# A change to a kernel

A Trainium2 kernel in Tile for eight cores. Each change is traced through the code before it is run; then its result is given, and at the end why.

## The reference

~~~python
import math
import jax, jax.numpy as jnp
from jax import lax
import numpy as np
D_MODEL = 1024
BATCH = 1
SEQ = 1024
DEPTH = 1
N_META = 16
CONV_WIDTH = 3
D_CONV = D_MODEL
CONV_GROUPS = 16
SB_HEAD_DIM = 64
SB_HEADS = 16
D_ATTN = SB_HEADS * SB_HEAD_DIM
N_BRANCH = 2
D_IN = 3 * D_CONV + 3 * D_ATTN + N_BRANCH * D_MODEL
D_FF = 2816
Q_BLOCK = 128
RMS_EPS = 1e-6
kernel_name = "hybrid_shortconv_stickbreaking_convffn_block"
def rms_norm(x, g):
    xf = x.astype(jnp.float32)
    y = xf * lax.rsqrt(jnp.mean(xf * xf, axis=-1, keepdims=True) + RMS_EPS)
    return (y * g.astype(jnp.float32)).astype(x.dtype)
def causal_dwconv(x, w):
    k, c = w.shape
    return lax.conv_general_dilated(
        x, w.reshape(k, 1, c).astype(x.dtype),
        window_strides=(1,), padding=[(k - 1, 0)],
        dimension_numbers=("NWC", "WIO", "NWC"),
        feature_group_count=c)
def stick_breaking_attention(q, k, v):
    seq_len = q.shape[1]
    scale = 1.0 / math.sqrt(q.shape[-1])
    bounds = [(0, N_META)] + [(s, min(s + Q_BLOCK, seq_len))
                              for s in range(N_META, seq_len, Q_BLOCK)]
    outs = []
    for q0, q1 in bounds:
        qb = q[:, q0:q1]
        kb = k[:, :q1]
        vb = v[:, :q1].astype(jnp.float32)
        z = jnp.einsum("bqhd,bkhd->bhqk", qb, kb,
                       preferred_element_type=jnp.float32) * scale
        t_idx = jnp.arange(q0, q1)[:, None]
        s_idx = jnp.arange(q1)[None, :]
        causal = s_idx < t_idx
        log_beta = jax.nn.log_sigmoid(z)
        log_fail = jnp.where(causal, log_beta - z, 0.0)
        survive = lax.cumsum(log_fail, axis=3, reverse=True) - log_fail
        a = jnp.where(causal, jnp.exp(log_beta + survive), 0.0)
        o = jnp.einsum("bhqk,bkhd->bqhd", a, vb)
        outs.append(o.astype(v.dtype))
    return jnp.concatenate(outs, axis=1)
def hybrid_mixer(xn, w_in, conv_w_mix, w_proj_conv, w_proj_attn, b_gate, w_out):
    bsz, seq_len, _ = xn.shape
    h = xn @ w_in
    splits = np.cumsum([D_CONV, D_CONV, D_CONV, D_ATTN, D_ATTN, D_ATTN, D_MODEL])
    b_c, c_c, h_c, q, k, v, g_conv, g_attn = jnp.split(h, list(splits), axis=-1)
    y_conv = b_c * causal_dwconv(c_c * h_c, conv_w_mix)
    branch_conv = y_conv @ w_proj_conv
    hd = (bsz, seq_len, SB_HEADS, SB_HEAD_DIM)
    o = stick_breaking_attention(q.reshape(hd), k.reshape(hd), v.reshape(hd))
    branch_attn = o.reshape(bsz, seq_len, D_ATTN) @ w_proj_attn
    gate_conv = jax.nn.sigmoid(g_conv + b_gate[0])
    gate_attn = jax.nn.sigmoid(g_attn + b_gate[1])
    merged = gate_conv * branch_conv + gate_attn * branch_attn
    return merged @ w_out
def conv_gated_mlp(xn, w_up_gate, conv_w_ffn, w_down):
    u, g = jnp.split(xn @ w_up_gate, 2, axis=-1)
    u = causal_dwconv(u, conv_w_ffn)
    return (jax.nn.gelu(u) * g) @ w_down
def setup_float32(seed: int = 0) -> dict:
    key = jax.random.key(0)
    ks = jax.random.split(key, 16)
    f32 = jnp.float32
    def normal(k, shape, scale):
        return jax.random.normal(k, shape, f32) * scale
    def gain(k):
        return 1.0 + normal(k, (DEPTH, D_MODEL), 0.05)
    return {
        "x": normal(ks[0], (BATCH, SEQ, D_MODEL), 1.0),
        "meta_tokens": normal(ks[1], (N_META, D_MODEL), 1.0),
        "g_pre_mix": gain(ks[2]),
        "w_in": normal(ks[3], (DEPTH, D_MODEL, D_IN), D_MODEL ** -0.5),
        "conv_w_mix": normal(ks[4], (DEPTH, CONV_WIDTH, D_CONV), CONV_WIDTH ** -0.5),
        "w_proj_conv": normal(ks[5], (DEPTH, D_CONV, D_MODEL), D_CONV ** -0.5),
        "w_proj_attn": normal(ks[6], (DEPTH, D_ATTN, D_MODEL), D_ATTN ** -0.5),
        "b_gate": normal(ks[7], (DEPTH, N_BRANCH, D_MODEL), 0.02),
        "w_out": normal(ks[8], (DEPTH, D_MODEL, D_MODEL), D_MODEL ** -0.5),
        "g_post_mix": gain(ks[9]),
        "g_pre_ffn": gain(ks[10]),
        "w_up_gate": normal(ks[11], (DEPTH, D_MODEL, 2 * D_FF), D_MODEL ** -0.5),
        "conv_w_ffn": normal(ks[12], (DEPTH, CONV_WIDTH, D_FF), CONV_WIDTH ** -0.5),
        "w_down": normal(ks[13], (DEPTH, D_FF, D_MODEL), D_FF ** -0.5),
        "g_post_ffn": gain(ks[14]),
    }
def reference_float32(x, meta_tokens, g_pre_mix, w_in, conv_w_mix, w_proj_conv, w_proj_attn,
              b_gate, w_out, g_post_mix, g_pre_ffn, w_up_gate, conv_w_ffn, w_down,
              g_post_ffn):
    bsz = x.shape[0]
    meta = jnp.broadcast_to(meta_tokens[None].astype(x.dtype), (bsz, N_META, D_MODEL))
    h = jnp.concatenate([meta, x], axis=1)
    for layer in range(DEPTH):
        mix = hybrid_mixer(rms_norm(h, g_pre_mix[layer]), w_in[layer], conv_w_mix[layer],
                           w_proj_conv[layer], w_proj_attn[layer], b_gate[layer],
                           w_out[layer])
        h = h + rms_norm(mix, g_post_mix[layer])
        ffn = conv_gated_mlp(rms_norm(h, g_pre_ffn[layer]), w_up_gate[layer],
                             conv_w_ffn[layer], w_down[layer])
        h = h + rms_norm(ffn, g_post_ffn[layer])
    return h[:, N_META:, :]
_drawn_inputs = setup_float32
def setup_float32(seed=0):
    import zlib
    import numpy as np
    out = dict(_drawn_inputs(seed))
    spreads = {}
    factors = {'b_gate': 8.0}
    for name, (base, spread) in spreads.items():
        noise = np.random.default_rng([zlib.crc32(name.encode()), seed]).standard_normal(out[name].shape)
        drawn = base * np.exp(spread * noise) if base else spread * noise
        out[name] = __import__('jax').numpy.asarray(drawn.astype(out[name].dtype))
    for name, factor in factors.items():
        out[name] = (out[name] * factor).astype(out[name].dtype)
    return out
def setup_inputs():
    return {k: jnp.asarray(v).astype(jnp.bfloat16) for k, v in setup_float32(0).items()}
def reference(**inputs):
    out = reference_float32(**{k: v.astype(jnp.float32) for k, v in inputs.items()})
    return jax.tree.map(lambda v: v.astype(jnp.bfloat16), out)
~~~

## The kernel

This version passes the check below.

~~~python
from concourse import mybir
import concourse.bass as bass
from concourse.replica_groups import get_cc_xor_peer_info
bf = mybir.dt.bfloat16
f16 = mybir.dt.float16
f32 = mybir.dt.float32
AF = mybir.ActivationFunctionType
ALU = mybir.AluOpType
ET = mybir.EngineType
GROUPS = [list(range(8))]
EPS = 1e-6
ALL8 = ("core_a", "core_b", "hbm")
def input_shard_spec():
    return {
        "x": (None, ALL8, None),
        "conv_w_mix": (None, None, ALL8),
        "conv_w_ffn": (None, None, ALL8),
    }
class Filler:
    def __init__(self, *gens):
        self.gens = list(gens)
        self.done = 0
    def upto(self, cols):
        self.run(cols - self.done)
    def add(self, g):
        self.gens.append(g)
    def run(self, cols):
        while cols > 0 and self.gens:
            n = next(self.gens[0], None)
            if n is None:
                self.gens.pop(0)
            else:
                cols -= n
                self.done += n
    def drain(self):
        self.run(1 << 60)
class Part:
    def __init__(self, T, half, off, rows, gout):
        self.half, self.off, self.rows, self.gout = half, off, rows, gout
        self.ways = 128 // rows
        self.cols = 1024 // self.ways
        nm = f"{half}_{off}"
        self.hrow = T([128, self.cols], bf, "hrow" + nm)
        self.s = T([128, 3], f32, "sf" + nm)
def kernel(tc, ins, outs):
    nc = tc.nc
    with tc.sbuf_pool(name="sb", bufs=1) as sb, tc.sbuf_pool(name="wk", bufs=2) as wk, tc.psum_pool(
        name="pp", bufs=2
    ) as pp:
        with tc.manual_schedule(engines={ET.PE, ET.DVE, ET.Activation, ET.SP}):
            body(tc, nc, ins, outs[0], sb, wk, pp)
def body(tc, nc, ins, out, sb, wk, pp):
    sy, sc, ve, po, pe = nc.sync, nc.scalar, nc.vector, nc.gpsimd, nc.tensor
    SYNC = mybir.DependencyInfo(mybir.DependencyClass.Sync, mybir.DependencyReason.DATA)
    def T(shape, dt, name, tag=None):
        return sb.tile(shape, dt, name=name, tag=tag or name)
    def after(ins_, dep):
        tc.add_manual_dep(ins_.ins, dep.ins.name, SYNC, reason="load order")
    def colsT(ap):
        return ap.rearrange("(k p) n -> p k n", p=128)
    xr = T([128, 1024], bf, "xr", "s4")
    mr = T([16, 1024], bf, "mr", "s3")
    vr = T([52, 128], bf, "vr")
    po.memset(vr[:], 0.0)
    sy.dma_start(out=xr[:], in_=ins["x"][0])
    sy.dma_start(out=mr[:], in_=ins["meta_tokens"][:, :])
    sy.dma_start(out=vr[0:8, :], in_=ins["g_pre_mix"][0].rearrange("(k p) -> k p", p=128))
    pid_s = sy.partition_id()
    pid_v = ve.partition_id()
    w_in = ins["w_in"][0]
    w6 = T([128, 6, 8, 128], bf, "w6", "w6")
    wq, wk_, wv, wb, wc, wh = (w6[:, i] for i in range(6))
    def win_cols(w, off):
        return sy.dma_start(out=w, in_=colsT(w_in[:, bass.ds(pid_s * 128 + off, 128)]))
    win_cols(wq, 3072)
    win_cols(wk_, 4096)
    for r0, s in ((8, "g_post_mix"), (16, "g_pre_ffn")):
        sy.dma_start(out=vr[r0 : r0 + 8, :], in_=ins[s][0].rearrange("(k p) -> k p", p=128))
    sy.dma_start(out=vr[40:43, :], in_=ins["conv_w_mix"][0])
    for m in range(3):
        n = min(128, 352 - 128 * m)
        sy.dma_start(out=vr[43 + 3 * m : 46 + 3 * m, :n], in_=ins["conv_w_ffn"][0][:, 128 * m : 128 * m + n])
    sy.dma_start(out=vr[24:40, :], in_=ins["b_gate"][0].rearrange("b (k p) -> (b k) p", p=128))
    idb = T([128, 128], bf, "idb")
    epsc = T([128, 1], f32, "epsc")
    po.memset(epsc[:], EPS)
    po.memset(idb[:], 0.0)
    po.affine_select(
        out=idb[:], in_=idb[:], pattern=[[-1, 128]], compare_op=ALU.not_equal, fill=1.0, base=0, channel_multiplier=1
    )
    dmy = T([128, 1], f32, "dmy")
    def preload(func):
        sc.activation(out=dmy[:], in_=epsc[:], func=func)
    preload(AF.Sqrt)
    junk = T([128, 1024], bf, "junk", "s2")
    xnT = T([128, 8, 1040], bf, "xnT", "xnT")
    xo = T([128, 8, 130], bf, "xo")
    xT = T([128, 8, 130], bf, "xT")
    hall = T([128, 9, 16], bf, "hall")
    xh = T([128, 16], bf, "xh")
    xs = T([128, 1024], bf, "xs", "s0")
    ms = T([16, 1024], bf, "ms", "s1")
    ss = T([128, 4], f32, "ss")
    vec = T([128, 52], f32, "vec")
    vec1 = T([128, 8], f32, "vec1")
    sc.activation(out=junk[:, 0:512], in_=xr[:, 0:512], func=AF.Square, accum_out=ss[:, 0:1])
    ve.scalar_tensor_tensor(
        out=junk[:, 512:1024],
        in0=xr[:, 512:1024],
        scalar=1.0,
        in1=xr[:, 512:1024],
        op0=ALU.mult,
        op1=ALU.mult,
        accum_out=ss[:, 1:2],
    )
    pv1 = pp.tile([128, 8], bf, name="pv1", tag="O")
    pe.transpose(pv1[:], vr[0:8, :], idb[0:8, 0:8])
    ve.tensor_scalar(out=ss[:, 1:2], in0=ss[:, 1:2], scalar1=1.0 / 1024, scalar2=EPS, op0=ALU.mult, op1=ALU.add)
    sc.activation(out=ss[:, 2:3], in_=ss[:, 0:1], func=AF.Sqrt, scale=1.0 / 1024, bias=ss[:, 1:2])
    ve.tensor_copy(vec1[:], pv1[:])
    ve.reciprocal(out=ss[:, 2:3], in_=ss[:, 2:3])
    for h in range(2):
        c = slice(512 * h, 512 * h + 512)
        ve.tensor_scalar(out=xs[:, c], in0=xr[:, c], scalar1=ss[:, 2:3], scalar2=None, op0=ALU.mult)
    tps = []
    for g in range(2):
        tp = pp.tile([128, 4, 128], bf, name="tp", tag="A")
        tps.append(tp)
        for k in range(4):
            c = 512 * g + 128 * k
            pe.transpose(tp[:, k, :], xs[:, c : c + 128], idb[:])
    sm = T([16, 2], f32, "sm")
    sc.activation(out=junk[:16, :], in_=mr[:, :], func=AF.Square, accum_out=sm[:, 0:1])
    sc.activation(out=sm[:, 1:2], in_=sm[:, 0:1], func=AF.Sqrt, scale=1.0 / 1024, bias=epsc[:16, :])
    preload(AF.Sigmoid)
    evac = []
    for k in range(0, 8, 2):
        evac.append(
            ve.tensor_tensor(
                out=xo[:, k : k + 2, 2:130],
                in0=tps[k // 4][:, k % 4 : k % 4 + 2, :],
                in1=vec1[:, k : k + 2].unsqueeze(2).broadcast_to([128, 2, 128]),
                op=ALU.mult,
            )
        )
    ve.reciprocal(out=sm[:, 1:2], in_=sm[:, 1:2])
    ve.tensor_scalar(out=ms[:], in0=mr[:], scalar1=sm[:, 1:2], scalar2=None, op0=ALU.mult)
    tm = pp.tile([128, 8, 16], bf, name="tm", tag="P")
    for k in range(8):
        pe.transpose(tm[:, k, :], ms[0:16, 128 * k : 128 * k + 128], idb[0:16, 0:16])
    ve.tensor_tensor(out=xnT[:, :, 0:16], in0=tm[:], in1=vec1[:].unsqueeze(2).broadcast_to([128, 8, 16]), op=ALU.mult)
    queue = []
    def load(fn):
        d = fn()
        if queue:
            if len(queue) >= 3:
                after(d, queue[-3])
        queue.append(d)
    lq = []
    def plan(fn):
        lq.append(fn)
    def pump(n):
        for _ in range(min(n, len(lq))):
            queue.append(lq.pop(0)())
    first = win_cols(wv, 5120)
    after(first, evac[3])
    queue.append(first)
    load(lambda: win_cols(wc, 1024))
    load(lambda: win_cols(wh, 2048))
    load(lambda: win_cols(wb, 0))
    wg = [T([128, 4, 2048], bf, f"wg{i}", f"big{i}") for i in range(2)]
    for i in range(2):
        for k in range(4):
            r0 = 512 * i + 128 * k
            load(lambda: sy.dma_start(out=wg[i][:, k, :], in_=w_in[r0 : r0 + 128, 6144:8192]))
    wpc = T([128, 8, 1024], bf, "wpc", "w1")
    wpa = T([128, 8, 1024], bf, "wpa", "w2")
    wo = T([128, 8, 1024], bf, "wo", "w3")
    for w, s in ((wpc, "w_proj_conv"), (wpa, "w_proj_attn"), (wo, "w_out")):
        for k in range(0, 8, 2):
            plan(lambda w=w, s=s, k=k: sy.dma_start(out=w[:, k : k + 2, :], in_=colsT(ins[s][0][128 * k : 128 * k + 256, :])))
    gout = {n: T([128, 8 * n], bf, f"gout{n}") for n in (64, 32)}
    for n, g in gout.items():
        for h in range(128 // n):
            plan(
                lambda g=g, n=n, h=h: sy.dma_start(
                    out=g[n * h : n * h + n, :],
                    in_=ins["g_post_ffn"][0:1, 8 * n * h : 8 * n * h + 8 * n].partition_broadcast(n),
                )
            )
    wdr = ins["w_down"][0].rearrange("(R q) n -> q R n", q=352)
    wd = [None] * 3
    def load_wd(m, tag):
        wd[m] = T([128, 8, 1024], bf, f"wd{m}", tag)
        n = min(128, 352 - 128 * m)
        for g in range(4):
            load(
                lambda: sy.dma_start(
                    out=wd[m][:n, 2 * g : 2 * g + 2, :], in_=wdr[128 * m : 128 * m + n, 2 * g : 2 * g + 2, :]
                )
            )
    y_all = T([128, 8, 130], bf, "y_all")
    o_all = T([128, 8, 130], bf, "o_all")
    with tc.collective(replica_groups=GROUPS, shared_outs=[xnT[:, :, 16:1040], hall[:, 1:9, :]], sems=5) as cc:
        for i in range(4):
            cc.remote_dma_broadcast_einops(
                xnT[:, 2 * i : 2 * i + 2, 16:1040],
                xo[:, 2 * i : 2 * i + 2, 2:130],
                remote_sem=cc.sems[i],
                repeat="R p k t -> S p k (R t)",
            )
        for i in range(4):
            cc.wait_inc(cc.sems[i], 16, acquire=[xnT[:, 2 * i : 2 * i + 2, 16:1040]])
        ones = T([128, 128], bf, "ones")
        po.memset(ones[:], 1.0)
        msk = T([128, 128], f32, "msk")
        po.memset(msk[:], 1.0)
        po.affine_select(
            out=msk[:], in_=msk[:], pattern=[[1, 128]], compare_op=ALU.is_ge, fill=0.0, base=0, channel_multiplier=-1
        )
        qT = T([128, 1040], f16, "qT")
        kT = T([128, 1040], f16, "kT")
        v = T([128, 9, 128], bf, "v")
        po.memset(v[:, 8, :], 0.0)
        pairm = {n: T([128, 128], f32, f"pairm{n}") for n in (64, 32)}
        for n, t in pairm.items():
            for t0 in range(0, 128, n):
                po.memset(t[t0 : t0 + n], 0.0)
                po.affine_select(
                    out=t[t0 : t0 + n],
                    in_=t[t0 : t0 + n],
                    pattern=[[0, 128 // n], [-1, n]],
                    compare_op=ALU.not_equal,
                    fill=1.0,
                    base=0,
                    channel_multiplier=1,
                )
        tr = pp.tile([128, 8, 128], bf, name="tr", tag="A")
        for k in range(8):
            pe.transpose(tr[:, k, :], xr[:, 128 * k : 128 * k + 128], idb[:])
        ve.tensor_copy(xT[:, :, 2:130], tr[:])
        tm2 = pp.tile([128, 8, 16], bf, name="tm2", tag="P")
        for k in range(8):
            pe.transpose(tm2[:, k, :], mr[0:16, 128 * k : 128 * k + 128], idb[0:16, 0:16])
        ve.tensor_copy(hall[:, 0, :].rearrange("p (k t) -> p k t", k=8), tm2[:, :, 14:16])
        ve.tensor_copy(xh[:].rearrange("p (k t) -> p k t", k=8), xT[:, :, 128:130])
        cc.remote_dma_broadcast_einops(hall[:, 1:9, :], xh[:], remote_sem=cc.sems[4], repeat="R p m -> S p R m")
        cc.wait_inc(cc.sems[4], 16, acquire=[hall[:, 1:9, :]])
    pq = pp.tile([128, 2, 512], f32, name="pq", tag="A")
    pk = pp.tile([128, 2, 512], f32, name="pk", tag="A")
    pqk = pp.tile([128, 2, 16], f32, name="pqk", tag="P")
    for k in range(8):
        for t in (0, 1):
            for w, p in ((wk_, pk), (wq, pq)):
                c0 = 16 + 512 * t
                pe.matmul(p[:, t, :], w[:, k, :], xnT[:, k, c0 : c0 + 512], start=(k == 0), stop=(k == 7))
    for i, w in enumerate((wq, wk_)):
        for k in range(8):
            pe.matmul(pqk[:, i, :], w[:, k, :], xnT[:, k, 0:16], start=(k == 0), stop=(k == 7))
    for t in (0, 1):
        c0 = 16 + 512 * t
        sc.copy(out=kT[:, c0 : c0 + 512], in_=pk[:, t, :])
        ve.tensor_copy(qT[:, 528 - 512 * t : 1040 - 512 * t], pq[:, 1 - t, :])
        if t == 0:
            ve.tensor_copy(kT[:, 0:16], pqk[:, 1, :])
            ve.tensor_copy(qT[:, 0:16], pqk[:, 0, :])
    pv2 = pp.tile([128, 52], bf, name="pv2", tag="O")
    pe.transpose(pv2[:], vr[:, :], idb[0:52, 0:52])
    ve.tensor_copy(vec[:], pv2[:])
    cwm32 = vec[:, 40:43]
    cwf32 = vec[:, 43:52].rearrange("p (m j) -> p m j", m=3)
    c_sb = T([128, 1040], bf, "c_sb", "s0")
    chp = T([128, 1042], bf, "chp", "s1")
    y1 = T([128, 1040], bf, "y1", "s2")
    ysrc = T([128, 1040], bf, "ysrc", "s3")
    h_sb = T([128, 1040], bf, "h_sb", "s5")
    b_sb = T([128, 1040], bf, "b_sb", "s6")
    TT = [(0, 512), (512, 512), (1024, 16)]
    def v_work():
        for g in (1, 0, 2):
            pv = pp.tile([128, 4, 128], f32, name="pv", tag="P")
            for b in range(4 * g, min(4 * g + 4, 9)):
                m, c0 = (128, 16 + 128 * b) if b < 8 else (16, 0)
                for k in range(8):
                    pe.matmul(
                        pv[:m, b - 4 * g, :],
                        xnT[:, k, c0 : c0 + m],
                        wv[:, k, :],
                        start=(k == 0),
                        stop=(k == 7),
                    )
                    if k % 4 == 3:
                        yield 512
            if g < 2:
                sc.copy(out=v[:, 4 * g : 4 * g + 4, :], in_=pv[:])
            else:
                sc.copy(out=v[0:16, 8, :], in_=pv[0:16, 0, :])
    def proj(w, t0, n, p):
        for k in range(8):
            pe.matmul(p[:, :n], w[:, k, :], xnT[:, k, t0 : t0 + n], start=(k == 0), stop=(k == 7))
            yield n
    later = []
    def flush_later():
        while later:
            later.pop(0)()
    def conv_taps():
        ve.tensor_tensor(out=chp[:, 2:1042], in0=c_sb[:], in1=h_sb[:], op=ALU.mult)
        ve.tensor_scalar(out=y1[:], in0=chp[:, 2:1042], scalar1=cwm32[:, 2:3], scalar2=None, op0=ALU.mult)
    def conv_tap(j):
        ve.scalar_tensor_tensor(
            out=y1[:],
            in0=chp[:, j : j + 1040],
            scalar=cwm32[:, j : j + 1],
            in1=y1[:],
            op0=ALU.mult,
            op1=ALU.add,
        )
    def conv_done():
        ve.tensor_tensor(out=ysrc[:], in0=b_sb[:], in1=y1[:], op=ALU.mult)
    def conv_work():
        ve.memset(chp[:, 0:2], 0.0)
        for w, dst in ((wc, c_sb), (wh, h_sb), (wb, b_sb)):
            for t0, n in TT:
                p = pp.tile([128, 512], f32, name="pj", tag="P")
                yield from proj(w, t0, n, p)
                sc.copy(out=dst[:, t0 : t0 + n], in_=p[:, :n])
            if w is wh:
                later.append(conv_taps)
                later.append(lambda: conv_tap(1))
                later.append(lambda: conv_tap(0))
        later.append(conv_done)
    ve.tensor_copy(
        xT[:, :, 0:2].unsqueeze(1),
        hall[:, bass.ds(pid_v, 1), :].rearrange("p o (k t) -> p o k t", k=8),
    )
    ve.tensor_copy(xo[:, :, 0:2], xnT[:, :, bass.ds(pid_v * 128 + 14, 2)])
    HALF = [(0, 66), (66, 64)]
    gt = [T([128, 16, n], bf, f"gt{i}") for i, (_, n) in enumerate(HALF)]
    hT = [T([128, 8, n], bf, f"hT{i}") for i, (_, n) in enumerate(HALF)]
    junk2 = T([128, 512], bf, "junk2")
    PARTS = [Part(T, 0, 0, 64, gout[64]), Part(T, 1, 0, 32, gout[32]), Part(T, 1, 32, 32, gout[32])]
    rr = [[T([128, n], f32, f"r{i}{j}") for j in range(2)] for i, (_, n) in enumerate(HALF)]
    def gates(i):
        c0, n = HALF[i]
        for m0 in range(0, 16, 4):
            p = pp.tile([128, 4, n], f32, name="pg", tag="P")
            for m in range(m0, m0 + 4):
                c = slice(128 * m, 128 * m + 128)
                for k in range(8):
                    pe.matmul(
                        p[:, m - m0, :], wg[k // 4][:, k % 4, c], xo[:, k, c0 : c0 + n], start=(k == 0), stop=(k == 7)
                    )
                yield 8 * n
            for m in range(m0, m0 + 4):
                sc.activation(out=gt[i][:, m, :], in_=p[:, m - m0, :], func=AF.Sigmoid, bias=vec[:, 24 + m : 25 + m])
    def two_banks(i):
        p = pp.tile([128, 2, 512], f32, name="pw", tag="A")
        n = HALF[i][1]
        return p[:, :, 0 : 4 * n].rearrange("p g (m t) -> p g m t", m=4)
    def square(w, src, c0, n, p):
        for m in range(8):
            for k in range(8):
                pe.matmul(
                    p[:, m // 4, m % 4, :],
                    w[:, k, 128 * m : 128 * m + 128],
                    src[:, k, c0 : c0 + n],
                    start=(k == 0),
                    stop=(k == 7),
                )
            yield 8 * n
    def g4(ap):
        return ap.rearrange("p (g m) t -> p g m t", g=2)
    def conv_mm(i, p):
        yield from square(wpc, y_all, *HALF[i], p)
    def conv_ev(i, p):
        for g in range(2):
            s = slice(4 * g, 4 * g + 4)
            ve.tensor_tensor(out=t1[i][:, s, :], in0=gt[i][:, s, :], in1=p[:, g], op=ALU.mult)
    def attn_mm(i, p):
        yield from square(wpa, o_all, *HALF[i], p)
    def attn_ev(i, p):
        for g in range(2):
            s = slice(4 * g, 4 * g + 4)
            s8 = slice(8 + 4 * g, 12 + 4 * g)
            ve.tensor_tensor(out=t2[i][:, s, :], in0=gt[i][:, s8, :], in1=p[:, g], op=ALU.mult)
            ve.tensor_tensor(out=mg[i][:, s, :], in0=t1[i][:, s, :], in1=t2[i][:, s, :], op=ALU.add)
    def out_mm(i, p):
        yield from square(wo, mg[i], 0, HALF[i][1], p)
    def out_ev(i, p):
        n = HALF[i][1]
        for g in range(2):
            s = slice(4 * g, 4 * g + 4)
            sc.activation(out=sq[i][:, s, :], in_=p[:, g], func=AF.Square)
            ve.tensor_tensor(
                out=mx[i][:, s, :],
                in0=p[:, g],
                in1=vec[:, 8:16][:, s].unsqueeze(2).broadcast_to([128, 4, n]),
                op=ALU.mult,
            )
    def norm_sum(i, j):
        n = HALF[i][1]
        ps = pp.tile([128, 66], f32, name="ps", tag="O")
        for k in range(8):
            pe.matmul(ps[:, :n], ones[:], sq[i][:, k, :], start=(k == 0), stop=(k == 7))
        r = rr[i][j]
        sc.activation(out=r[:], in_=ps[:, :n], func=AF.Sqrt, scale=1.0 / 1024, bias=epsc[:])
        ve.reciprocal(out=r[:], in_=r[:])
        return r[:].unsqueeze(1).broadcast_to([128, 8, n])
    def norm_res(i):
        c0, n = HALF[i]
        r = norm_sum(i, 0)
        ve.tensor_tensor(out=hT[i][:], in0=mx[i], in1=r, op=ALU.mult)
        ve.tensor_tensor(out=hT[i][:], in0=hT[i][:], in1=xT[:, :, c0 : c0 + n], op=ALU.add)
        sc.activation(out=sq[i], in_=hT[i][:], func=AF.Square)
    def norm_x2(i):
        n = HALF[i][1]
        r = norm_sum(i, 1)
        for g in range(2):
            s = slice(4 * g, 4 * g + 4)
            ve.tensor_tensor(
                out=x2[i][:, s, :],
                in0=hT[i][:, s, :],
                in1=rr[i][1][:].unsqueeze(1).broadcast_to([128, 4, n]),
                op=ALU.mult,
            )
    def rows(i):
        for p in PARTS:
            if p.half != i:
                continue
            ph = pp.tile([128, p.cols], bf, name="ph", tag="O")
            q = 8 // p.ways
            for k in range(8):
                pe.transpose(
                    ph[p.rows * (k // q) : p.rows * (k // q) + p.rows, 128 * (k % q) : 128 * (k % q) + 128],
                    hT[i][:, k, p.off + HALF[i][1] - 64 : p.off + HALF[i][1] - 64 + p.rows],
                    idb[:],
                )
            ve.tensor_copy(p.hrow[:], ph[:])
    osrc = T([128, 1040], bf, "osrc", "s4")
    ORDER = [7, 6, 5, 4, 3, 2, 1, 0, 8]
    fs, as_ = {}, {}
    def span(i):
        return (16 + 128 * i, 128, 144 + 128 * i) if i < 8 else (0, 16, 16)
    fbufs = [T([128, 2, 1041], f32, f"fbuf{j}", f"f{j}") for j in range(2)]
    zs = {}
    def scores(i):
        q0, m, n = span(i)
        x = max(0, n - 1024)
        pz = [pp.tile([128, 1024], f32, name=f"pz{h}", tag="A") for h in range(2)]
        px = [pp.tile([128, 16], f32, name=f"px{h}", tag="P") for h in range(2)] if x else None
        zs[i] = pz, px
        for c0 in range(x, n, 512):
            w = min(512, n - c0)
            for h in range(2):
                r = slice(64 * h, 64 * h + 64)
                pe.matmul(pz[h][:m, c0 - x : c0 - x + w], qT[r, q0 : q0 + m], kT[r, c0 : c0 + w], start=True, stop=True)
        if x:
            for h in range(2):
                r = slice(64 * h, 64 * h + 64)
                pe.matmul(px[h][:m, :], qT[r, q0 : q0 + m], kT[r, 0:x], start=True, stop=True)
        fill.done += 2 * n
    def fade(i, h):
        q0, m, n = span(i)
        x = max(0, n - 1024)
        f = fs[i] = fbufs[ORDER.index(i) % 2]
        pz, px = zs[i]
        sc.activation(out=f[:m, h, x:n], in_=pz[h][:m, 0 : n - x], func=AF.Sigmoid, scale=-0.125)
        if x:
            sc.activation(out=f[:m, h, 0:x], in_=px[h][:m], func=AF.Sigmoid, scale=-0.125)
        survive(i, h)
    def survive(i, h):
        q0, m, n = span(i)
        f = fs[i]
        if h == 0:
            as_[i] = abuf(i)
        a = as_[i]
        ve.memset(f[:m, h, n : n + 1], 1.0)
        ve.tensor_tensor(out=f[:m, h, n - m : n], in0=f[:m, h, n - m : n], in1=msk[:m, 0:m], op=ALU.max)
        g = f[:m, h, 0:n][:, ::-1]
        ve.tensor_tensor_scan(out=g, data0=g, data1=g, initial=1.0, op0=ALU.mult, op1=ALU.bypass)
        po.tensor_tensor(out=a[:m, h, 0:16], in0=f[:m, h, 1:17], in1=f[:m, h, 0:16], op=ALU.subtract)
        if i < 8:
            po.tensor_tensor(out=a[:, h, 128:], in0=f[:, h, 17 : n + 1], in1=f[:, h, 16:n], op=ALU.subtract)
            if i >= 3:
                flip(i, h, h + 1)
            elif h == 1:
                flip(i, 0, 2)
    abufs = [T([128, 2, 1152], bf, f"abuf{j}", f"a{j}") for j in range(2)]
    for t in abufs:
        po.memset(t[:], 0.0)
    def abuf(i):
        if i == 8:
            return T([16, 2, 16], bf, "abuf8")[:]
        w = 128 * (i + 2)
        return abufs[ORDER.index(i) % 2][:].rearrange("p h s -> p (h s)")[:, 0 : 2 * w].rearrange("p (h s) -> p h s", h=2)
    def blocks(i):
        return [8] + list(range(i + 1))
    def flip(i, h0, h1):
        if i == 8:
            return
        if h0 == 0:
            aTs[i] = wk.tile([128, 18, 128], bf, name="aT")
        sy.dma_start_transpose(
            out=aTs[i][:, h0 * (i + 2) : h1 * (i + 2), :], in_=as_[i][:, h0:h1].rearrange("p h s -> p (h s)")
        )
    def mix_v(i, aT):
        acc = pp.tile([128, 128], f32, name="acc", tag="O")
        bl = blocks(i)
        for x, j in enumerate(bl):
            for h in range(2):
                pe.matmul(
                    acc[64 * h : 64 * h + 64, :],
                    v[:, j, 64 * h : 64 * h + 64],
                    aT[:, h * len(bl) + x, :],
                    start=(x == 0),
                    stop=(x == len(bl) - 1),
                )
        sc.copy(out=osrc[:, 16 + 128 * i : 144 + 128 * i], in_=acc[:])
    def flip8():
        aT = T([16, 2, 16], bf, "aT8")
        pt = pp.tile([128, 8, 128], bf, name="pt", tag="O")
        for h in range(2):
            pe.transpose(pt[:16, h, 0:16], as_[8][0:16, h, 0:16], idb[0:16, 0:16])
        sc.copy(out=aT[:], in_=pt[:16, 0:2, 0:16])
        return aT
    def mix_v8(aT):
        acc = pp.tile([128, 128], f32, name="acc", tag="O")
        for h in range(2):
            pe.matmul(
                acc[64 * h : 64 * h + 64, 0:16], v[0:16, 8, 64 * h : 64 * h + 64], aT[:, h, :], start=True, stop=True
            )
        sc.copy(out=osrc[:, 0:16], in_=acc[:, 0:16])
    conv = conv_work()
    fill = Filler(v_work(), conv, gates(0), gates(1))
    aTs = {}
    def mix(i):
        if i == 8:
            mix_v8(flip8())
        else:
            mix_v(i, aTs[i])
    def at(t):
        fill.upto(int((t - 28.0) * 1950))
    def step(t, fn, *args):
        at(t)
        fn(*args)
    step(28.0, scores, 7)
    fade(7, 0)
    fade(7, 1)
    step(30.3, scores, 6)
    fade(6, 0)
    fade(6, 1)
    step(33.0, scores, 5)
    step(35.6, fade, 5, 0)
    step(38.0, fade, 5, 1)
    pump(2)
    step(39.5, scores, 4)
    step(40.3, fade, 4, 0)
    step(41.5, mix, 7)
    step(42.5, fade, 4, 1)
    pump(2)
    step(43.8, scores, 3)
    step(44.5, fade, 3, 0)
    step(45.5, mix, 6)
    step(46.5, fade, 3, 1)
    pump(1)
    step(47.5, scores, 2)
    step(48.2, fade, 2, 0)
    step(49.6, mix, 5)
    step(50.0, fade, 2, 1)
    pump(1)
    step(51.5, scores, 1)
    step(52.7, mix, 4)
    step(53.5, fade, 1, 0)
    step(54.5, fade, 1, 1)
    pump(1)
    step(55.0, scores, 0)
    fade(0, 0)
    fade(0, 1)
    scores(8)
    fade(8, 0)
    fade(8, 1)
    while conv in fill.gens:
        fill.run(1)
    flush_later()
    mix(3)
    step(58.0, mix, 2)
    step(59.0, mix, 8)
    step(60.0, mix, 1)
    step(61.0, mix, 0)
    pump(len(lq))
    pool2 = [T([128, 2, 1040], bf, f"pool2_{i}", f"a{i}") for i in range(2)]
    def halves(j, r):
        return [pool2[j][:, r, 8 * c0 : 8 * (c0 + n)].rearrange("p (k t) -> p k t", k=8) for c0, n in HALF]
    mg, mx, sq, x2 = halves(0, 0), halves(0, 1), halves(1, 0), halves(1, 1)
    lates = [T([128, 2, 1040], f32, f"late{i}", f"f{i}") for i in range(2)]
    t1 = [lates[0][:, i, 0 : 8 * n].rearrange("p (m t) -> p m t", m=8) for i, (_, n) in enumerate(HALF)]
    t2 = [lates[1][:, 0, 0 : 8 * n].rearrange("p (m t) -> p m t", m=8) for i, (_, n) in enumerate(HALF)]
    xn2 = [T([128, 8, 8, n_], bf, f"xn2{i}", "xnT" if i == 0 else "xn2b") for i, (_, n_) in enumerate(HALF)]
    a_all = [T([128, 8, 3, 64], bf, f"a_all{i}") for i in range(2)]
    with tc.collective(
        replica_groups=GROUPS,
        shared_outs=[y_all[:], o_all[:], xn2[0][:], xn2[1][:], a_all[0][:], a_all[1][:]],
        sems=18,
    ) as cc:
        def exchange(dst, src, s):
            cc.remote_dma_broadcast_einops(
                dst[:, :, 2:130], src[:, 16:1040], remote_sem=cc.sems[s], rearrange="R p (S t) -> S p R t"
            )
            cc.remote_dma_broadcast_einops(
                dst[:, :, 0:2],
                src[:, 14:1038].rearrange("p (S t) -> p S t", S=8)[:, :, 0:2],
                remote_sem=cc.sems[s + 1],
                rearrange="R p S m -> S p R m",
            )
            cc.wait_inc(cc.sems[s], 16, acquire=[dst[:, :, 2:130]])
            cc.wait_inc(cc.sems[s + 1], 16, acquire=[dst[:, :, 0:2]])
        exchange(y_all, ysrc, 14)
        exchange(o_all, osrc, 16)
        fill.drain()
        preload(AF.Sqrt)
        pcA = two_banks(0)
        Filler(conv_mm(0, pcA)).drain()
        conv_ev(0, pcA)
        paA = two_banks(0)
        Filler(attn_mm(0, paA)).drain()
        attn_ev(0, paA)
        pcB = two_banks(1)
        Filler(conv_mm(1, pcB)).drain()
        conv_ev(1, pcB)
        poA = two_banks(0)
        Filler(out_mm(0, poA)).drain()
        out_ev(0, poA)
        paB = two_banks(1)
        fB = Filler(attn_mm(1, paB))
        fB.run(1600)
        norm_res(0)
        fB.drain()
        attn_ev(1, paB)
        norm_x2(0)
        def gather_x2(i):
            for j in range(4):
                cc.remote_dma_broadcast_einops(
                    xn2[i][:, 2 * j : 2 * j + 2].rearrange("p k R t -> p k (R t)"),
                    x2[i][:, 2 * j : 2 * j + 2, :],
                    remote_sem=cc.sems[4 * i + j],
                    repeat="R p k t -> S p k (R t)",
                )
            for j in range(4):
                cc.wait_inc(cc.sems[4 * i + j], 16, acquire=[xn2[i][:, 2 * j : 2 * j + 2]])
        gather_x2(0)
        wu = T([128, 8, 704], bf, "wu", "w6")
        for s in range(2):
            load(
                lambda: sy.dma_start(
                    out=wu[:, :, 352 * s : 352 * s + 352],
                    in_=colsT(ins["w_up_gate"][0][:, bass.ds(pid_s * 352 + 2816 * s, 352)]),
                )
            )
        load_wd(0, "big0")
        load_wd(1, "big1")
        for k in range(8):
            ve.tensor_scalar(
                out=wu[:, k, :], in0=wu[:, k, :], scalar1=vec[:, 16 + k : 17 + k], scalar2=None, op0=ALU.mult
            )
        rows(0)
        poB = two_banks(1)
        Filler(out_mm(1, poB)).drain()
        out_ev(1, poB)
        load_wd(2, "w2")
        uat = T([128, 2, 3, 8, 130], bf, "uat", "w1")
        ua = uat[:, 0]
        aT = [uat[:, 1, :, :, 64 * i : 64 * i + 64] for i in range(2)]
        def up_mm(i, m, pu, pg):
            nm = min(128, 352 - 128 * m)
            off = HALF[i][1] - 64
            for k in range(8):
                lu = wu[:, k, 128 * m : 128 * m + nm]
                lg = wu[:, k, 352 + 128 * m : 352 + 128 * m + nm]
                if i == 0:
                    for h in range(2):
                        pe.matmul(
                            pu[:nm, h, 0:264], lu, xn2[0][:, k, 4 * h : 4 * h + 4, :], start=(k == 0), stop=(k == 7)
                        )
                else:
                    pe.matmul(pu[:nm, 0, :], lu, xn2[1][:, k], start=(k == 0), stop=(k == 7))
                pe.matmul(pg[:nm, :], lg, xn2[i][:, k, :, off:], start=(k == 0), stop=(k == 7))
                yield 1040
        def up_ev(i, m, pu, pg):
            nm = min(128, 352 - 128 * m)
            if i == 0:
                for h in range(2):
                    sc.copy(
                        out=ua[:nm, m, 4 * h : 4 * h + 4, 0:66],
                        in_=pu[:nm, h, 0:264].rearrange("p (R t) -> p R t", R=4),
                    )
            else:
                sc.copy(out=ua[:nm, m, :, 66:130], in_=pu[:nm, 0, :].rearrange("p (R t) -> p R t", R=8))
            c1 = wk.tile([128, 8, 64], bf, name="c1")
            o = 64 * i
            ve.tensor_scalar(
                out=c1[:nm], in0=ua[:nm, m, :, o + 2 : o + 66], scalar1=cwf32[:nm, m, 2:3], scalar2=None, op0=ALU.mult
            )
            for j in (1, 0):
                ve.scalar_tensor_tensor(
                    out=c1[:nm],
                    in0=ua[:nm, m, :, o + j : o + j + 64],
                    scalar=cwf32[:nm, m, j : j + 1],
                    in1=c1[:nm],
                    op0=ALU.mult,
                    op1=ALU.add,
                )
            def fin():
                sc.activation(out=c1[:nm], in_=c1[:nm], func=AF.Gelu_apprx_tanh)
                ve.tensor_tensor(
                    out=aT[i][:nm, m], in0=pg[:nm, :].rearrange("p (R t) -> p R t", R=8), in1=c1[:nm], op=ALU.mult
                )
                s = cc.sems[8 + 3 * i + m]
                cc.remote_dma_broadcast_einops(
                    a_all[i][:nm, :, m, :],
                    aT[i][:nm, m],
                    remote_sem=s,
                    rearrange="R p S t -> S p R t",
                )
                cc.wait_inc(s, 16, acquire=[a_all[i][:nm, :, m, :]])
            return fin
        def up_tiles():
            return (
                pp.tile([128, 2, 512], f32, name="pu", tag="A"),
                pp.tile([128, 512], f32, name="pg2", tag="P"),
            )
        pu, pg = up_tiles()
        f0 = Filler(up_mm(0, 0, pu, pg))
        f0.run(2000)
        norm_res(1)
        f0.run(4000)
        norm_x2(1)
        f0.drain()
        rows(1)
        gather_x2(1)
        gall = T([128, 2, 8, 512], bf, "gall", "w3")
        flat = gall[:].rearrange("p a R n -> p (a R n)")
        gath = []
        o = 0
        for p in PARTS:
            gath.append(flat[:, o : o + 8 * p.cols].rearrange("p (R n) -> p R n", R=8))
            o += 8 * p.cols
        for g in gath:
            po.memset(g[:, 1:8], 0.0)
        fin = up_ev(0, 0, pu, pg)
        fin()
        for i, m in ((0, 1), (0, 2), (1, 0), (1, 1), (1, 2)):
            pu, pg = up_tiles()
            Filler(up_mm(i, m, pu, pg)).drain()
            up_ev(i, m, pu, pg)()
        preload(AF.Sqrt)
    with tc.collective(replica_groups=GROUPS, shared_outs=[g[:, 1:8] for g in gath], sems=3) as cc:
        def down(p, pd):
            i = p.half
            for m in range(3):
                nm = min(128, 352 - 128 * m)
                for R in range(8):
                    for h in range(p.ways):
                        pe.matmul(
                            pd[p.rows * h : p.rows * h + p.rows, :],
                            a_all[i][:nm, R, m, p.off : p.off + p.rows],
                            wd[m][:nm, R, p.cols * h : p.cols * h + p.cols],
                            start=(m == 0 and R == 0),
                            stop=(m == 2 and R == 7),
                        )
                    yield p.cols
        def finish(j, p, pd):
            tf = lates[1][:, 1, 0 : p.cols]
            pt = pp.tile([128, 1], f32, name="pt", tag="P")
            pe.matmul(pt[:], pairm[p.rows][:], p.s[:, 0:1], start=True, stop=True)
            sc.activation(out=p.s[:, 1:2], in_=pt[:], func=AF.Sqrt, scale=1.0 / 1024, bias=epsc[:])
            ve.reciprocal(out=p.s[:, 2:3], in_=p.s[:, 1:2])
            ve.scalar_tensor_tensor(
                out=tf, in0=pd[:], scalar=p.s[:, 2:3], in1=p.gout[:], op0=ALU.mult, op1=ALU.mult
            )
            ve.tensor_tensor(out=gath[j][:, 0, :], in0=tf, in1=p.hrow[:], op=ALU.add)
            for arm in tc.SwitchCoreId([ET.Pool], n=128):
                rank = arm.logical % 8
                if rank:
                    to = get_cc_xor_peer_info(arm.logical, rank)
                    cc.remote_dma(
                        gath[j][:, rank, :],
                        gath[j][:, 0, :],
                        remote_sem=cc.sems[j],
                        pid=to.peer_pid,
                        routing_id=to.peer_routing_id,
                        dma_engine_mask=to.peer_dma_mask,
                    )
                else:
                    cc.wait_entry_barrier(synchronizes=[gath[j][:, 1:8]])
                    n = 0
                    for r in range(1, 8):
                        n += get_cc_xor_peer_info(arm.logical + r, r).peer_dma_mask.bit_count()
                    cc.wait_inc(cc.sems[j], n, acquire=[gath[j][:, 1:8]])
        prev = None
        for j, p in enumerate(PARTS):
            pd = pp.tile([128, p.cols], f32, name="pd", tag="O")
            f = Filler(down(p, pd))
            if prev:
                f.run(1800)
                finish(*prev)
            f.drain()
            sc.activation(out=junk2[:, 0 : p.cols], in_=pd[:], func=AF.Square, accum_out=p.s[:, 0:1])
            prev = (j, p, pd)
        finish(*prev)
    ov = out[0].rearrange("(R t) n -> t R n", R=8)
    for j, p in enumerate(PARTS):
        t0 = 64 * p.half + p.off
        for h in range(p.ways):
            r, c = slice(p.rows * h, p.rows * h + p.rows), slice(p.cols * h, p.cols * h + p.cols)
            (sy if h % 2 == 0 else sc).dma_start(out=ov[t0 : t0 + p.rows, :, c], in_=gath[j][r])
~~~

## The check

Each version is built for the chip and then run in the instruction-level simulator with its race detector on. The run must end, and the outputs must be finite and agree with the reference within bounds. A version can fail by a data race, a semaphore race, a deadlock, NaN or inf, wrong values, a read of memory that it has not written, or a refusal by the build. The simulator fills memory that was never written with NaN and refuses most reads of bytes that still belong to an earlier tile. Tile gives a tile its slot at its first write; tiles of one tag take their slots in the order in which the code first writes them, while other ready work may be reordered; a deadlock over slots is found when the kernel is built.

## Change 1, to the kernel above

~~~diff
--- before.py
+++ after.py
@@ -176,7 +176,7 @@
     wpc = T([128, 8, 1024], bf, "wpc", "w1")
     wpa = T([128, 8, 1024], bf, "wpa", "w2")
     wo = T([128, 8, 1024], bf, "wo", "w3")
-    for w, s in ((wpc, "w_proj_conv"), (wpa, "w_proj_attn"), (wo, "w_out")):
+    for w, s in ((wpa, "w_proj_attn"), (wpc, "w_proj_conv"), (wo, "w_out")):
         for k in range(0, 8, 2):
             plan(lambda w=w, s=s, k=k: sy.dma_start(out=w[:, k : k + 2, :], in_=colsT(ins[s][0][128 * k : 128 * k + 256, :])))
     gout = {n: T([128, 8 * n], bf, f"gout{n}") for n in (64, 32)}
@@ -370,19 +370,19 @@
             yield 8 * n
     def g4(ap):
         return ap.rearrange("p (g m) t -> p g m t", g=2)
-    def conv_mm(i, p):
-        yield from square(wpc, y_all, *HALF[i], p)
-    def conv_ev(i, p):
-        for g in range(2):
-            s = slice(4 * g, 4 * g + 4)
-            ve.tensor_tensor(out=t1[i][:, s, :], in0=gt[i][:, s, :], in1=p[:, g], op=ALU.mult)
     def attn_mm(i, p):
         yield from square(wpa, o_all, *HALF[i], p)
     def attn_ev(i, p):
         for g in range(2):
             s = slice(4 * g, 4 * g + 4)
             s8 = slice(8 + 4 * g, 12 + 4 * g)
-            ve.tensor_tensor(out=t2[i][:, s, :], in0=gt[i][:, s8, :], in1=p[:, g], op=ALU.mult)
+            ve.tensor_tensor(out=t1[i][:, s, :], in0=gt[i][:, s8, :], in1=p[:, g], op=ALU.mult)
+    def conv_mm(i, p):
+        yield from square(wpc, y_all, *HALF[i], p)
+    def conv_ev(i, p):
+        for g in range(2):
+            s = slice(4 * g, 4 * g + 4)
+            ve.tensor_tensor(out=t2[i][:, s, :], in0=gt[i][:, s, :], in1=p[:, g], op=ALU.mult)
             ve.tensor_tensor(out=mg[i][:, s, :], in0=t1[i][:, s, :], in1=t2[i][:, s, :], op=ALU.add)
     def out_mm(i, p):
         yield from square(wo, mg[i], 0, HALF[i][1], p)
@@ -438,6 +438,7 @@
             ve.tensor_copy(p.hrow[:], ph[:])
     osrc = T([128, 1040], bf, "osrc", "s4")
     ORDER = [7, 6, 5, 4, 3, 2, 1, 0, 8]
+    BIG = (7, 6, 5, 4, 3, 2)
     fs, as_ = {}, {}
     def span(i):
         return (16 + 128 * i, 128, 144 + 128 * i) if i < 8 else (0, 16, 16)
@@ -447,7 +448,7 @@
         q0, m, n = span(i)
         x = max(0, n - 1024)
         pz = [pp.tile([128, 1024], f32, name=f"pz{h}", tag="A") for h in range(2)]
-        px = [pp.tile([128, 16], f32, name=f"px{h}", tag="P") for h in range(2)] if x else None
+        px = [pp.tile([128, 16], f32, name=f"px{h}", tag="O") for h in range(2)] if x else None
         zs[i] = pz, px
         for c0 in range(x, n, 512):
             w = min(512, n - c0)
@@ -458,7 +459,7 @@
             for h in range(2):
                 r = slice(64 * h, 64 * h + 64)
                 pe.matmul(px[h][:m, :], qT[r, q0 : q0 + m], kT[r, 0:x], start=True, stop=True)
-        fill.done += 2 * n
+        fill.done += n
     def fade(i, h):
         q0, m, n = span(i)
         x = max(0, n - 1024)
@@ -478,13 +479,12 @@
         ve.tensor_tensor(out=f[:m, h, n - m : n], in0=f[:m, h, n - m : n], in1=msk[:m, 0:m], op=ALU.max)
         g = f[:m, h, 0:n][:, ::-1]
         ve.tensor_tensor_scan(out=g, data0=g, data1=g, initial=1.0, op0=ALU.mult, op1=ALU.bypass)
-        po.tensor_tensor(out=a[:m, h, 0:16], in0=f[:m, h, 1:17], in1=f[:m, h, 0:16], op=ALU.subtract)
+        sub = po if i in BIG else ve
+        sub.tensor_tensor(out=a[:m, h, 0:16], in0=f[:m, h, 1:17], in1=f[:m, h, 0:16], op=ALU.subtract)
         if i < 8:
-            po.tensor_tensor(out=a[:, h, 128:], in0=f[:, h, 17 : n + 1], in1=f[:, h, 16:n], op=ALU.subtract)
-            if i >= 3:
+            sub.tensor_tensor(out=a[:, h, 128:], in0=f[:, h, 17 : n + 1], in1=f[:, h, 16:n], op=ALU.subtract)
+            if i in BIG:
                 flip(i, h, h + 1)
-            elif h == 1:
-                flip(i, 0, 2)
     abufs = [T([128, 2, 1152], bf, f"abuf{j}", f"a{j}") for j in range(2)]
     for t in abufs:
         po.memset(t[:], 0.0)
@@ -495,14 +495,25 @@
         return abufs[ORDER.index(i) % 2][:].rearrange("p h s -> p (h s)")[:, 0 : 2 * w].rearrange("p (h s) -> p h s", h=2)
     def blocks(i):
         return [8] + list(range(i + 1))
+    slots = [T([128, 2 * (i + 2), 128], bf, f"aT{i}") for i in (7, 6, 5)]
+    def aT_of(i):
+        return slots[ORDER.index(i) % 3]
     def flip(i, h0, h1):
+        sy.dma_start_transpose(
+            out=aT_of(i)[:, h0 * (i + 2) : h1 * (i + 2), :], in_=as_[i][:, h0:h1].rearrange("p h s -> p (h s)")
+        )
+    def turn(i):
+        pt = pp.tile([128, 8, 128], bf, name="pt", tag="O")
         if i == 8:
+            for h in range(2):
+                pe.transpose(pt[:16, h, 0:16], as_[8][0:16, h, 0:16], idb[0:16, 0:16])
+            sc.copy(out=aT8[:], in_=pt[:16, 0:2, 0:16])
             return
-        if h0 == 0:
-            aTs[i] = wk.tile([128, 18, 128], bf, name="aT")
-        sy.dma_start_transpose(
-            out=aTs[i][:, h0 * (i + 2) : h1 * (i + 2), :], in_=as_[i][:, h0:h1].rearrange("p h s -> p (h s)")
-        )
+        n = i + 2
+        for h in range(2):
+            for b in range(n):
+                pe.transpose(pt[:, h * n + b, :], as_[i][:, h, 128 * b : 128 * b + 128], idb[:])
+        sc.copy(out=aT_of(i)[:, 0 : 2 * n, :], in_=pt[:, 0 : 2 * n, :])
     def mix_v(i, aT):
         acc = pp.tile([128, 128], f32, name="acc", tag="O")
         bl = blocks(i)
@@ -516,13 +527,8 @@
                     stop=(x == len(bl) - 1),
                 )
         sc.copy(out=osrc[:, 16 + 128 * i : 144 + 128 * i], in_=acc[:])
-    def flip8():
-        aT = T([16, 2, 16], bf, "aT8")
-        pt = pp.tile([128, 8, 128], bf, name="pt", tag="O")
-        for h in range(2):
-            pe.transpose(pt[:16, h, 0:16], as_[8][0:16, h, 0:16], idb[0:16, 0:16])
-        sc.copy(out=aT[:], in_=pt[:16, 0:2, 0:16])
-        return aT
+        fill.done += 150 * (i + 2)
+    aT8 = T([16, 2, 16], bf, "aT8")
     def mix_v8(aT):
         acc = pp.tile([128, 128], f32, name="acc", tag="O")
         for h in range(2):
@@ -532,12 +538,11 @@
         sc.copy(out=osrc[:, 0:16], in_=acc[:, 0:16])
     conv = conv_work()
     fill = Filler(v_work(), conv, gates(0), gates(1))
-    aTs = {}
     def mix(i):
         if i == 8:
-            mix_v8(flip8())
+            mix_v8(aT8)
         else:
-            mix_v(i, aTs[i])
+            mix_v(i, aT_of(i))
     def at(t):
         fill.upto(int((t - 28.0) * 1950))
     def step(t, fn, *args):
@@ -568,33 +573,11 @@
     step(49.6, mix, 5)
     step(50.0, fade, 2, 1)
     pump(1)
-    step(51.5, scores, 1)
-    step(52.7, mix, 4)
-    step(53.5, fade, 1, 0)
-    step(54.5, fade, 1, 1)
-    pump(1)
-    step(55.0, scores, 0)
-    fade(0, 0)
-    fade(0, 1)
-    scores(8)
-    fade(8, 0)
-    fade(8, 1)
+    step(51.0, scores, 1)
+    step(52.0, fade, 1, 0)
+    fade(1, 1)
     while conv in fill.gens:
         fill.run(1)
-    flush_later()
-    mix(3)
-    step(58.0, mix, 2)
-    step(59.0, mix, 8)
-    step(60.0, mix, 1)
-    step(61.0, mix, 0)
-    pump(len(lq))
-    pool2 = [T([128, 2, 1040], bf, f"pool2_{i}", f"a{i}") for i in range(2)]
-    def halves(j, r):
-        return [pool2[j][:, r, 8 * c0 : 8 * (c0 + n)].rearrange("p (k t) -> p k t", k=8) for c0, n in HALF]
-    mg, mx, sq, x2 = halves(0, 0), halves(0, 1), halves(1, 0), halves(1, 1)
-    lates = [T([128, 2, 1040], f32, f"late{i}", f"f{i}") for i in range(2)]
-    t1 = [lates[0][:, i, 0 : 8 * n].rearrange("p (m t) -> p m t", m=8) for i, (_, n) in enumerate(HALF)]
-    t2 = [lates[1][:, 0, 0 : 8 * n].rearrange("p (m t) -> p m t", m=8) for i, (_, n) in enumerate(HALF)]
     xn2 = [T([128, 8, 8, n_], bf, f"xn2{i}", "xnT" if i == 0 else "xn2b") for i, (_, n_) in enumerate(HALF)]
     a_all = [T([128, 8, 3, 64], bf, f"a_all{i}") for i in range(2)]
     with tc.collective(
@@ -614,28 +597,52 @@
             )
             cc.wait_inc(cc.sems[s], 16, acquire=[dst[:, :, 2:130]])
             cc.wait_inc(cc.sems[s + 1], 16, acquire=[dst[:, :, 0:2]])
+        step(53.2, mix, 4)
+        step(54.0, scores, 0)
+        fade(0, 0)
+        fade(0, 1)
+        scores(8)
+        fade(8, 0)
+        fade(8, 1)
+        step(55.5, mix, 3)
+        step(56.5, turn, 1)
+        step(57.0, mix, 2)
+        step(57.5, turn, 0)
+        step(57.8, mix, 1)
+        turn(8)
+        step(58.5, mix, 0)
+        mix(8)
+        flush_later()
+        exchange(o_all, osrc, 16)
         exchange(y_all, ysrc, 14)
-        exchange(o_all, osrc, 16)
+        pump(len(lq))
         fill.drain()
+        pool2 = [T([128, 2, 1040], bf, f"pool2_{i}", f"a{i}") for i in range(2)]
+        def halves(j, r):
+            return [pool2[j][:, r, 8 * c0 : 8 * (c0 + n)].rearrange("p (k t) -> p k t", k=8) for c0, n in HALF]
+        mg, mx, sq, x2 = halves(0, 0), halves(0, 1), halves(1, 0), halves(1, 1)
+        lates = [T([128, 2, 1040], f32, f"late{i}", f"f{i}") for i in range(2)]
+        t1 = [lates[0][:, i, 0 : 8 * n].rearrange("p (m t) -> p m t", m=8) for i, (_, n) in enumerate(HALF)]
+        t2 = [lates[1][:, 0, 0 : 8 * n].rearrange("p (m t) -> p m t", m=8) for i, (_, n) in enumerate(HALF)]
         preload(AF.Sqrt)
+        paA = two_banks(0)
+        Filler(attn_mm(0, paA)).drain()
+        attn_ev(0, paA)
         pcA = two_banks(0)
         Filler(conv_mm(0, pcA)).drain()
         conv_ev(0, pcA)
-        paA = two_banks(0)
-        Filler(attn_mm(0, paA)).drain()
-        attn_ev(0, paA)
-        pcB = two_banks(1)
-        Filler(conv_mm(1, pcB)).drain()
-        conv_ev(1, pcB)
+        paB = two_banks(1)
+        Filler(attn_mm(1, paB)).drain()
+        attn_ev(1, paB)
         poA = two_banks(0)
         Filler(out_mm(0, poA)).drain()
         out_ev(0, poA)
-        paB = two_banks(1)
-        fB = Filler(attn_mm(1, paB))
+        pcB = two_banks(1)
+        fB = Filler(conv_mm(1, pcB))
         fB.run(1600)
         norm_res(0)
         fB.drain()
-        attn_ev(1, paB)
+        conv_ev(1, pcB)
         norm_x2(0)
         def gather_x2(i):
             for j in range(4):
~~~

### Trace

1. The hunks, in the diff's order.
 - Plan list: `wpa` is loaded before `wpc` (tags w2, w1).
 - `attn_ev` now writes `t1`. `conv_ev` writes `t2` and `mg`.
 - A `BIG` tuple is added. `px` moves from PSUM tag P to tag O. `fill.done` grows by n instead of 2n.
 - `survive`: blocks 1, 0 and 8 subtract on VectorE, and only blocks 7 to 2 call `flip`.
 - `aT` from pool `wk` (two rotating slots) becomes three fixed tiles `slots`, picked by `ORDER.index(i) % 3`. `turn` transposes blocks 1, 0 and 8 on TensorE through tag O.
 - `mix_v` adds to `fill.done`. `aT8` is made early, and `aTs` goes.
 - The tail of the attention moves inside the collective, `o_all` is exchanged before `y_all`, and `pump(len(lq))` and the pool2/late tiles move later.
 - The order of attention and convolution products is swapped.

2. Load order. The lambdas bind `w`, `s` and `k`, and each weight keeps its own tile. `pump(len(lq))` still precedes the first `attn_mm`, so each weight is written before it is read. This closes.

3. Swapped evacuations. For i=0, `attn_ev(0)` writes `t1[0]`, then `conv_ev(0)` writes `t2[0]` and `mg[0]`, then `out_mm(0)` reads `mg[0]`. For i=1, `attn_ev(1, paB)` writes `t1[1]` and `conv_ev(1, pcB)` runs after `fB.drain()`. `t2[0]` and `t2[1]` share `lates[1][:, 0]`, but both uses are on VectorE and the views are of one tile, so they are ordered. Gates keep their halves: `s8` for attention, `s` for convolution. Closed.

4. PSUM tags. A holds two slots of two banks (`[128,1024]` f32 is 4 KiB), while P and O hold two one-bank slots each, making 8 banks. `px` exists only for i=7 (n=1040, x=16): two O tiles, which follow `pv1` and `pv2`, both already evacuated. Their reader is `fade(7,h)`, before the next O tile, `acc` of `mix(7)`. No cycle over slots. In `turn`, `pt` is `[128,8,128]` bf16, 2 KiB. For i=1, n=3 and blocks 0 to 5 are used; for i=0, n=2 and blocks 0 to 3. All fit in one bank. The Trainium skill's PSUM page says a transpose of 2-byte elements overwrites two slots to a word; even runs of 128 and 16 keep each pair aligned.

5. Subtraction on VectorE. For i=1, `a` is a bf16 SBUF tile and both inputs are slices of `f`, same start partition, legal. For i=8, m=16 and n=16, so `f[:16,h,1:17]` uses the column n that `ve.memset` set to 1. For i=0, n=144: `a[:,h,128:]` is 128 wide and `f[:,h,17:145]` is 128 wide. The shapes agree.

6. What `turn` reads. `as_[1]` is abuf 0 (index 6) and `as_[0]` is abuf 1 (index 7). Block 8 has its own tile, so nothing overwrites abuf 0 before `turn(1)`. Columns 16 to 127 of head 1 may hold finite values left by a wider layout, but they multiply `v[16:128, 8, :]`, which `po.memset(v[:, 8, :], 0.0)` zeroed. Closed.

7. Space. Growth is 4608+4096+3584 = 12288 bytes against 2·4608 = 9216 removed, so +3072. Main terms in bytes per partition: w6 12288, xnT 16640, big0 and big1 32768, w1 to w3 49152, f0 and f1 16656, a0 and a1 9216, new aT 12288, xn2b 8192, a_all 6144, c1 2048. Seventeen tiles of about 2080 (s0 to s6, xo, xT, y_all, o_all, qT, kT, the two gt, and the hT pair taken as one) come to about 35 KB. The remainder (v, gout, hrow, junk2, rr, masks, small vectors) is near 9.5 KB. The itemised total comes to about 209,700, against about 208 KiB. About 3 KiB remains before rounding; the sum does not show an overflow.

8. The aT tiles. Indices: 7→0, 6→1, 5→2, 4→0, 3→1, 2→2, 1→0, 0→1. Question: is tile 0 read by `mix(7)` before block 4 writes it? The step lines, in code order, are
 `step(40.3, fade, 4, 0)`
 `step(41.5, mix, 7)`
 `step(42.5, fade, 4, 1)`.
 `fade(4,0)` calls `survive(4,0)`, which calls `flip(4, 0, 1)`, and that writes `aT_of(4)[:, 0:6, :]`. `ORDER.index(4)` is 3, and 3 % 3 is 0, so this is the tile written by `flip(7, ...)`. `mix(7)` comes later in the code.

9. Could a wait protect it? Formerly `wk.tile` made a new tile for each block, and a new tile waits for release of the old one in its slot, so the old contents lived until their reader. Now it is the same tile object. Its dependencies follow traced order: `flip(4,0,1)` is a write after the writes of `flip(7)`, and `mix(7)` is a read after the write of `flip(4,0,1)`. The read is therefore ordered after the overwrite. This is no race: each pair has an edge, in the wrong sense for the data.

10. Values. `mix_v(7)` uses head 0 blocks `aT[:, 0..8, :]` for keys [8,0,1,...,7]. Blocks 0 to 5 now hold block 4's weights for keys [8,0,1,2,3,4], and blocks 6 to 8 still hold block 7's for keys 5, 6, 7. Block 5 is block 4's diagonal block, which carries most of its weight because stick-breaking weight lies near the query. So tokens 912 to 1039 get in head 0 a second mixture of `v` from key block 4, of order one.

11. Same pattern further on. `step(44.5, fade, 3, 0)` precedes `step(45.5, mix, 6)`: tile 1, blocks 0 to 4 of 16 overwritten. `step(48.2, fade, 2, 0)` precedes `step(49.6, mix, 5)`: tile 2, blocks 0 to 3 of 14. `turn(1)` (56.5) follows `mix(4)` (53.2), and `turn(0)` follows `mix(3)`; those two are sound. Every core has it for its first head, so half of the 16 heads are wrong over three of the eight query blocks.

12. Hangs and exchanges. SP's flips no longer wait on TensorE for a slot, so no new cycle arises there. `flush_later()` runs `conv_done` before `exchange(y_all, ysrc, 14)`, and `mix(0)` and `mix(8)` fill `osrc` before `exchange(o_all, osrc, 16)`. Semaphores 14 to 17 keep one exchange each. The conv generator is drained before the collective, so the reads of `xnT` are traced before `xn2[0]` takes its slot. The late tiles are first written after `fill.drain()` and after the last readers of f and a. All of this closes.

13. Weighing. The overwrite of the fixed aT tiles is certain on every schedule, since traced order enforces it. The overwritten data are finite and written, so neither NaN nor an unwritten read follows. The space sum is tight but within the limit. The forecast is finite output that differs from the reference in attention rows of blocks 5 to 7, carried through `w_proj_attn` to the result.

Verdict before the run: it gives wrong values (chance of passing: 4 in 100).

### Result

The version gave wrong values.

~~~text
AssertionError: relative error 1.845058e-01 > 2e-2
assert 0.18450581564346885 < 0.02
~~~

## Trying a fix

Steps 8 to 11 found it. The relative error 1.845058e-01 against 2e-2 is the finite damage of `flip(4, 0, 1)`, `flip(3, 0, 1)` and `flip(2, 0, 1)` traced before `mix(7)`, `mix(6)` and `mix(5)` on shared `slots` tiles. Each block needs its own tile, on three rotating tags.

~~~diff
--- before.py
+++ after.py
@@ -496,7 +496,9 @@
     def blocks(i):
         return [8] + list(range(i + 1))
-    slots = [T([128, 2 * (i + 2), 128], bf, f"aT{i}") for i in (7, 6, 5)]
+    aTs = {}
     def aT_of(i):
-        return slots[ORDER.index(i) % 3]
+        if i not in aTs:
+            aTs[i] = T([128, 2 * (i + 2), 128], bf, f"aT{i}", f"t{ORDER.index(i) % 3}")
+        return aTs[i]
     def flip(i, h0, h1):
         sy.dma_start_transpose(
~~~

Pool `sb` has `bufs=1`, so a new tile of one of these tags waits until the old one's readers are done; `flip(4, 0, 1)` waits for `mix(7)`, and blocks 3 and 2 likewise. The tags keep the sizes 18, 16 and 14 blocks, so space is unchanged. The new risk is a slot cycle: SP now waits for TensorE, but none of the mixes needs a later flip or load, and the reuse of `abufs` comes later still. A second hidden value fault is the remaining doubt. Chance of passing: 88 in 100.

The patched version passed the check.

The run confirms that the patched version builds, ends and agrees with the reference; it was not run on a chip. The patch cures the fault. It gives up the fixed `slots`, and SP's flips of blocks 4 to 2, with the loads queued behind them, again wait for TensorE to free a slot. "Each block needs its own tile" is too strong: fixed tiles also serve if each mix precedes the next write in the code.

## Why change 1 failed

The rule comes from Tile's ordering by traced accesses: on one tile object a read sees the last write that the code places before it. Before the change each of blocks 7 to 0 took a new `wk` tile, and from block 5 on its first write waited for the release of the older tile in that slot, so a flip could stand ahead of the older block's mix. A chip would compute the same wrong values, since the semaphores enforce the traced order (not run).

The trace in hindsight. The forecast of change 1 was right, and by the real cause: steps 8 to 11 decided it. Step 8 names the first pair and step 11 the two further ones. The counts of blocks recompute: 6 of 18, 5 of 16 and 4 of 14 overwritten.

Step 7's "Seventeen tiles of about 2080" is false: the names listed make sixteen (seven, six, two, one). Its remainder "near 9.5 KB" is also false: the tiles it names, small vectors included, come to about 11,000 bytes. The two errors nearly cancel, so the total of about 209,700 stands. The patched version keeps the same sizes under three tags, so its pass settles that the space suffices. It also settles the doubts on tag O, `turn`, the VectorE subtraction and the exchanges.

Step 12's statement that SP's flips no longer wait on TensorE for a slot holds for the failing version. In the patched version they wait for a slot again, and the build found no deadlock.

To carry over. When rotating pool tiles become fixed tiles picked by an index modulo, check for each reuse that the last reader of the old contents is written before the first new write, including writes hidden in helpers.
